# A change to a kernel

A Trainium2 kernel in raw Bass. Each change is traced through the code before it is run; then its result is given, and at the end why.

## The inputs

From the reference program:

~~~python
D_MODEL = 2048
BATCH = 1
SEQ = 256
DEPTH = 1
DEC_BATCH = 8
DEC_SEQ = 1
PAST_LEN = 1024
PAGE_SIZE = 128
A_HEADS = 8
A_DH = 128
A_W = A_HEADS * A_DH
MOBA_BLOCK = 256
MOBA_TOPK = 3
MOBA_Q_CHUNK = 32
T5_BUCKETS = 32
T5_MAX_DIST = 128
R_HEADS = 4
R_DK = 256
R_DV = 256
R_KW = R_HEADS * R_DK
R_VW = R_HEADS * R_DV
RET_CHUNK = 128
RET_ROPE_BASE = 10000.0
M_HEADS = 4
M_DH = 256
M_W = M_HEADS * M_DH
N_MEM = 256
D_FF = 5632
EPS = 1e-6
NEG_INF = -1e30
IN_SECTIONS = (A_W, A_W, A_W, R_KW, R_KW, R_VW, R_VW, M_W)
SPLIT_POINTS = tuple(int(s) for s in np.cumsum(IN_SECTIONS)[:-1])
IN_COLS = int(sum(IN_SECTIONS))
kernel_name = "hybrid_moba_retention_memory_decoder_step"
_drawn_inputs = setup_inputs
def setup_inputs(seed: int = 0) -> dict:
    key = jax.random.key(seed)
    ks = iter(jax.random.split(key, 48))
    n_pages = PAST_LEN // PAGE_SIZE
    used = DEC_BATCH * n_pages
    n_pool = used + used // 4
    def nrm(shape, scale):
        return jax.random.normal(next(ks), shape, jnp.float32) * scale
    def gain(shape):
        return 1.0 + nrm(shape, 0.05)
    page_table = jax.random.permutation(next(ks), n_pool)[:used].reshape(DEC_BATCH, n_pages).astype(jnp.int32)
    return {
        "x_prompt": nrm((BATCH, SEQ, D_MODEL), 1.0),
        "x_sample": nrm((DEC_BATCH, DEC_SEQ, D_MODEL), 1.0),
        "mem_prompt": nrm((BATCH, N_MEM, D_MODEL), 1.0),
        "cache_k": nrm((DEPTH, n_pool, PAGE_SIZE, A_HEADS, A_DH), 1.0),
        "cache_v": nrm((DEPTH, n_pool, PAGE_SIZE, A_HEADS, A_DH), 1.0),
        "cache_mem_k": nrm((DEPTH, DEC_BATCH, N_MEM, M_HEADS, M_DH), 1.0),
        "cache_mem_v": nrm((DEPTH, DEC_BATCH, N_MEM, M_HEADS, M_DH), 1.0),
        "state_ret": nrm((DEPTH, DEC_BATCH, R_HEADS, R_DK, R_DV), 0.1),
        "page_table": page_table,
        "t5_table": nrm((T5_BUCKETS, A_HEADS), 0.5),
        "ffn1_norm": gain((DEPTH, D_MODEL)),
        "ffn1_w1": nrm((DEPTH, D_MODEL, D_FF), D_MODEL ** -0.5),
        "ffn1_w3": nrm((DEPTH, D_MODEL, D_FF), D_MODEL ** -0.5),
        "ffn1_w2": nrm((DEPTH, D_FF, D_MODEL), D_FF ** -0.5),
        "mix_norm": gain((DEPTH, D_MODEL)),
        "mem_norm": gain((DEPTH, D_MODEL)),
        "w_in": nrm((DEPTH, D_MODEL, IN_COLS), D_MODEL ** -0.5),
        "w_mem_kv": nrm((DEPTH, D_MODEL, 2 * M_W), D_MODEL ** -0.5),
        "w_gate": nrm((DEPTH, D_MODEL, 3 * D_MODEL), D_MODEL ** -0.5),
        "b_gate": nrm((DEPTH, 3 * D_MODEL), 0.1),
        "w_br_moba": nrm((DEPTH, A_W, D_MODEL), A_W ** -0.5),
        "w_br_ret": nrm((DEPTH, R_VW, D_MODEL), R_VW ** -0.5),
        "w_br_mem": nrm((DEPTH, M_W, D_MODEL), M_W ** -0.5),
        "w_out": nrm((DEPTH, D_MODEL, D_MODEL), D_MODEL ** -0.5),
        "ffn2_norm": gain((DEPTH, D_MODEL)),
        "ffn2_w1": nrm((DEPTH, D_MODEL, D_FF), D_MODEL ** -0.5),
        "ffn2_w3": nrm((DEPTH, D_MODEL, D_FF), D_MODEL ** -0.5),
        "ffn2_w2": nrm((DEPTH, D_FF, D_MODEL), D_FF ** -0.5),
        "final_norm": gain((D_MODEL,)),
    }
def setup_inputs(seed=0):
    import zlib
    import numpy as np
    out = dict(_drawn_inputs(seed))
    spreads = {}
    factors = {'b_gate': 4.43, 'ffn2_norm': 3.003}
    for name, (base, spread) in spreads.items():
        noise = np.random.default_rng([zlib.crc32(name.encode()), seed]).standard_normal(out[name].shape)
        drawn = base * np.exp(spread * noise) if base else spread * noise
        out[name] = jnp.asarray(drawn.astype(out[name].dtype))
    for name, factor in factors.items():
        out[name] = (out[name] * factor).astype(out[name].dtype)
    return out
~~~

## The kernel

This version passes the check below. Parts that the changes do not touch are left out, as marked.

~~~python
import numpy as np
import concourse.bass as bass
import concourse.mybir as mybir
F32 = mybir.dt.float32
F32R = mybir.dt.float32r
I32 = mybir.dt.int32
ALU = mybir.AluOpType
ACT = mybir.ActivationFunctionType
AX = mybir.AxisListType
P = 128
D_MODEL, SEQ, DEC, PAST, PAGE = 2048, 256, 8, 1024, 128
A_HEADS, A_DH, MOBA_BLOCK, MOBA_TOPK, T5_BUCKETS, T5_MAX_DIST = 8, 128, 256, 3, 32, 128
R_HEADS, R_DK, R_DV, ROPE_BASE = 4, 256, 256, 10000.0
M_HEADS, M_DH, N_MEM = 4, 256, 256
BR_W = 1024
D_FF, EPS, NEG_INF = 5632, 1e-6, -1e30
N = SEQ + DEC
KT = D_MODEL // P
BT = BR_W // P
UK, UC = 8, 256
NPAGES = PAST // PAGE
N_BLOCKS = PAST // MOBA_BLOCK
HID = 16
FFN_BLOCKS = [(0, 16), (16, 16), (32, 12)]
B_MEM = 0
B_FFN1 = B_MEM + 2
FFN_BODIES = sum(n // 4 + 2 for _, n in FFN_BLOCKS)
B_IN = B_FFN1 + FFN_BODIES
B_IN_R, B_IN_M, B_IN_A = B_IN, B_IN + 4, B_IN + 5
B_GATE = B_IN + 8
B_OUT = B_GATE + 12
# ... lines 32 to 34 left out
C_QA, C_QR, C_QM = 0, 3 * BR_W, 7 * BR_W
GAMMA = [1.0 - 2.0 ** (-5 - h) for h in range(R_HEADS)]
def t5_bucket(n):
    exact = T5_BUCKETS // 2
    nf = np.maximum(n, 1).astype(np.float32)
    large = exact + (np.log(nf / exact) / np.float32(np.log(T5_MAX_DIST / exact))
                     * (T5_BUCKETS - exact)).astype(np.int32)
    return np.where(n < exact, n, np.minimum(large, T5_BUCKETS - 1))
def constants():
    half = R_DK // 2
    inv = (1.0 / (np.float32(ROPE_BASE) ** np.linspace(0.0, 1.0, half, dtype=np.float32))).astype(np.float32)
    pos = np.concatenate([np.arange(SEQ), np.full(DEC, PAST)]).astype(np.float32)
# ... lines 47 to 54 left out
    eye = np.eye(T5_BUCKETS, dtype=np.float32)
    return {
# ... lines 57 to 61 left out
        "bucket_prompt": np.ascontiguousarray(eye[:, t5_bucket(SEQ - 1 - np.arange(SEQ))]),
        "bucket_decode": np.ascontiguousarray(eye[:, t5_bucket(PAST - np.arange(PAST))]),
    }
def build(nc, d, o, sem, PS, block):
    base = -(-nc.sbuf_base // 64) * 64
    def at(name, shape, offset, dt=F32):
        return nc.alloc_sbuf_tensor_at(name, [P, *shape], dt, offset=base + offset)
# ... lines 69 to 73 left out
    A_SPLIT = A_RAW + 4 * UK * UC * 4
    A_EV = A_SPLIT + 4 * UK * UC * 4
    A_SMALL = A_EV + 8 * ROWT
    A_MID = A_SMALL + 2656
# ... lines 78 to 85 left out
    EV = at("EV", [8, N], A_EV)
# ... lines 87 to 94 left out
    ones = small("ones", [P])
    gT = small("gT", [P])
    rinv = small("rinv", [N])
    bias0 = small("bias0", [A_HEADS])
# ... lines 99 to 102 left out
    ptab = at("ptab", [DEC * NPAGES], A_MID + 33536, I32)
# ... lines 104 to 111 left out
    junk = at("junk", [D_MODEL], A_EV)
# ... lines 113 to 118 left out
    grow = at("grow", [P], A_EV)
    mkT0 = at("mkT0", [BT, N_MEM], A_MID)
    mvT0 = at("mvT0", [BT, N_MEM], A_MID + 8192)
    mkTok = at("mkTok", [2, BR_W], A_MID + 16384)
    mvTok0 = at("mvTok0", [2, BR_W], A_MID + 24576)
# ... lines 124 to 131 left out
    vrTok = at("vrTok", [2, BR_W], A_MID + 4 * T8)
# ... lines 133 to 136 left out
    vrS = at("vrS", [BR_W], HB + 2 * ROWT + 64)
    st = at("st", [2, 2, R_DV], HB + 2 * ROWT + 64)
    krTok = at("krTok", [2, BR_W], HB + 2 * ROWT + 64 + 4096)
    vB = at("vB", [2, BR_W], HB + 2 * ROWT + 64 + 4096)
# ... lines 141 to 144 left out
    sqb = at("sqb", [2, 2, SEQ], A_EV)
    attb = at("attb", [2, 2, SEQ], A_EV + 4096)
# ... lines 147 to 151 left out
    vaTok = at("vaTok", [2, BR_W], A_MID + 3 * T8)
    rows = at("rows", [3, BR_W], A_X)
    kaTok = at("kaTok", [2, BR_W], A_EV)
# ... lines 155 to 157 left out
    biasD = at("biasD", [NPAGES, A_HEADS], A_MID + 4 * T8 + 512)
    kvA = at("kvA", [V_RING, BR_W], A_MID)
    qBA = at("qBA", [2, BR_W], A_MID + 16384)
    orow = at("orow", [2, 2, P], A_EV + 4 * ROWT)
    DEC_A = A_MID + 24576
    Sb = at("Sb", [2, NPAGES, A_HEADS], A_EV + 4 * ROWT)
    accT = at("accT", [KT, N], A_X)
    omH = at("omH", [BT, N], HB, F32R)
    omL = at("omL", [BT, N], HB + T8, F32R)
    qmT = at("qmT", [BT, N], A_MID)
    mkT = at("mkT", [BT, N_MEM], A_MID + T8)
    mvTok = at("mvTok", [2, BR_W], A_MID + T8 + 8192)
    qmS = at("qmS", [BR_W], A_MID + T8 + 16384)
    kvM = at("kvM", [4, BR_W], A_MID + T8 + 20480)
    qBM = at("qBM", [2, BR_W], A_X)
# ... lines 173 to 182 stand in the diff
        g = where + 2 * w
        for k, n in enumerate(("mp", "mx", "se", "rd", "om", "eo", "t", "x1")):
            t[n] = at(f"{kind}_{n}", [DEC, heads], g + k * DEC * heads * 4)
        g += 8 * DEC * heads * 4
        t["oS"] = at(f"{kind}_oS", [BT, DEC], g)
        t["o2"] = at(f"{kind}_o2", [BT, DEC], g + 256)
        if kind == "A":
            t["gate"] = at("A_gate", [DEC, N_BLOCKS, heads], g + 512)
            t["excl"] = at("A_excl", [DEC, N_BLOCKS, heads], g + 1536)
            t["cmp"] = at("A_cmp", [DEC, heads], g + 2560)
        return t
# ... lines 194 to 200 stand in the diff
    pair_free = [sem(f"pair_free{p}") for p in range(2)]
    up_scaled, down_scaled, hid_hi, hid_ready = map(sem, ("up_scaled", "down_scaled", "hid_hi", "hid_ready"))
    gr_scaled, gate_scaled, merge_step = map(sem, ("gr_scaled", "gate_scaled", "merge_step"))
    sq_ready, sq_used, ms_ready, sqrt_ready, h_hi, h_ready = map(sem, (
        "sq_ready", "sq_used", "ms_ready", "sqrt_ready", "h_hi", "h_ready"))
    gain_turned, gain_set, mem_turned, mem_hi, mem_lo = map(sem, (
        "gain_turned", "gain_set", "mem_turned", "mem_hi", "mem_lo"))
    tok_sq, tok_ms, tok_sqrt, tok_diag, tok_ps, tok_r = map(sem, (
        "tok_sq", "tok_ms", "tok_sqrt", "tok_diag", "tok_ps", "tok_r"))
    x_turned, x_copied, kv_turned, kv_out = map(sem, ("x_turned", "x_copied", "kv_turned", "kv_out"))
# ... lines 211 to 216 left out
    gain_in, ident_in, rot_in, decay_in, t5_in, pt_in = map(sem, (
        "gain_in", "ident_in", "rot_in", "decay_in", "t5_in", "pt_in"))
    ones_set, mk_in = sem("ones_set"), sem("mk_in")
    stored = sem("stored")
    kept = sem("kept")
    turned, turn_out = sem("turned"), sem("turn_out")
    att_ps, att_sb, o_ps, o_sq, ms_ps, r_done, kd_ready, s_ps, s_out = map(sem, (
        "att_ps", "att_sb", "o_ps", "o_sq", "ms_ps", "r_done", "kd_ready", "s_ps", "s_out"))
    r_var, r_sqrt = sem("r_var"), sem("r_sqrt")
    st_sent = [sem(f"st_sent{p}") for p in range(2)]
    s_in = [sem(f"s_in{p}") for p in range(4)]
    vb_in = [sem(f"vb_in{p}") for p in range(2)]
    s_scaled, s_new, s_back = sem("s_scaled"), sem("s_new"), [
        sem(f"s_back{p}") for p in range(4)]
# ... lines 231 to 237 stand in the diff
    q_in = [sem(f"q_in{s}") for s in range(2)]
    qb_in = [sem(f"qb_in{s}") for s in range(2)]
    kq_ready = sem("kq_ready")
    gate_ps, sum_ps, d_sb, d_exp, d_max, d_maxall, d_logit = map(sem, (
        "gate_ps", "sum_ps", "d_sb", "d_exp", "d_max", "d_maxall", "d_logit"))
    own_ready, r_all_done, samp_sq, samp_ms, samp_var, samp_sqrt, m_done, a_done = map(sem, (
        "own_ready", "r_all_done", "samp_sq", "samp_ms", "samp_var", "samp_sqrt", "m_done", "a_done"))
    d_prob = sem("d_prob")
# ... lines 246 to 312 left out
    def sp_wide(sp, B, W, col, steps=(0, 1)):
# ... lines 314 to 335 left out
    def sp_gate_unit(sp, r, i, c, u):
        sp_unit_free(sp, i + (B_GATE + 4 * r), c, u)
# ... lines 338 to 346 left out
    def sp_page_number(sp, i, c, g):
        return sp.value_load(ptab[0:1, bass.ds(i * 2 * NPAGES + (c * NPAGES + g), 1)],
# ... lines 349 to 351 left out
        sp.wait_ge(kv_used[s], i4 + (DKA.base // 4 + 2 * c + g // 4))
        sp.dma_start(kvA[:, s, :], d["cache_k"][bass.ds(page, 1), :, :].rearrange("a p c -> (a p) c")
                     ).then_inc(page_full[s], 16)
    def sp_value_page(sp, page, k, g):
        s, _, used = v_slot(k, g)
        if used > 1:
            sp.wait_ge(kv_used[s], used - 1)
        sp.dma_start(kvA[:, s, :], d["cache_v"][bass.ds(page, 1), :, :].rearrange("a p c -> (a p) c")
                     ).then_inc(page_full[s], 16)
# ... lines 361 to 367 stand in the diff
            for c in range(2):
                sp.wait_ge(kv_used[3], i4 + (DKA.base // 4 + 2 * c - 2))
                sp.dma_start(qBA[:, c, :], scratch["qa"][bass.ds(i * 2 + c, 1), :].to_broadcast(
                    [P, BR_W])).then_inc(q_in[c], 16)
                for u in range(4):
                    nr, ni, n_c = (0, i, 1) if c == 0 else (1, 0, 0) if isinstance(i, int) else (0, i + 1, 0)
                    sp_unit_free(sp, ni + (B_GATE + 4 * nr), n_c, u)
                    pages = [sp_page_number(sp, i, c, 2 * u + j) for j in range(2)]
                    sp_gate_load(sp, nr, ni, n_c, u)
# ... lines 377 to 386 left out
        for k in range(DEC):
            for u in range(4):
                ni, n_c = (k // 2, 1) if k % 2 == 0 else (k // 2 + 1, 0)
                sp_unit_free(sp, B_GATE + 4 + ni, n_c, u)
                sp_gate_load(sp, *((1, ni) if ni < 4 else (2, 0)), n_c, u)
                for v in (8 * k + 2 * u + 4, 8 * k + 2 * u + 5):
                    if v < DEC * NPAGES:
# ... lines 394 to 410 left out
    def dve_split(dve, B, c, u, nk=UK, gate=False):
# ... lines 412 to 415 left out
    def nothing(*_):
        pass
    def split_body(split, eng, B, evac, nks=(8, 8, 8, 8), last=False, between=nothing):
        on_dve = split is dve_split
# ... lines 420 to 454 left out
    def pe_pair_free(pe, B, c, u):
        wait_count(pe, pair_free[u // 2], 2 * B + c)
    def pe_drained(pe, B):
        pe.wait_ge(pair_free[0], 2 * B)
        pe.wait_ge(pair_free[1], 2 * B)
    def pe_wide(pe, B, rhs, n=N, nk=UK, need=nothing, between=nothing):
# ... lines 461 to 472 left out
    def pe_ffn(pe, B0, which, first, sums):
        B, steps = B0, which * FFN_UPS
        for blk, (_, n) in enumerate(FFN_BLOCKS):
            if blk == 0:
                pe_wide(pe, B, (hH, hL), need=pe_h_needed(pe, 2 * which), between=first)
            with pe.Fori(1 if blk == 0 else 0, n // 4) as i:
                pe_wide(pe, i + B, (hH, hL))
            B += n // 4
            def hid_needed(slot):
                if slot < 2:
                    pe.wait_ge(hid_ready, steps + n // 4 * (slot + 1))
            if blk < 2:
                pe_wide(pe, B, (hidH, hidL), nk=n // 2, need=hid_needed)
                pe_wide(pe, B + 1, (hidH, hidL), nk=n // 2)
            else:
                pe_wide(pe, B, (hidH, hidL), nk=n // 2, need=hid_needed, between=lambda slot: sums(slot))
                pe_wide(pe, B + 1, (hidH, hidL), nk=n // 2, between=lambda slot: sums(8 + slot))
            B += 2
            steps += n // 2
    def pe_sums(pe, q, p):
        pe.wait_ge(sq_ready, 8 * q + p + 1)
        for k in range(2):
            last = nc.tensor.matmul(PS[:, 4, 0:N], ones[:, :], EV[:, 2 * (p % 4) + k, :],
                                    start=p == 0 and k == 0, stop=p == 7 and k == 1)
        last.then_inc(sq_used, 1)
    def pe_sums_between(pe, q):
        def between(slot):
            if slot % 2 and slot >= 3:
                pe_sums(pe, q, slot // 2 - 1)
        return between
    def pe_last_sum(pe, q):
        def between(slot):
            if slot == 0:
                pe_sums(pe, q, 7)
        return between
    def pe_gates(pe, r):
        def body(i):
            for c in range(2):
                B = i + (B_GATE + 4 * r)
# ... lines 512 to 537 left out
    def v_slot(k, g):
        v = NPAGES * k + g
        keys_full, keys_used = (DEC * NPAGES // 4, DKA.base // 4 + DEC * NPAGES // 4) if v % V_RING < 4 else (0, 0)
        return v % V_RING, 16 * (keys_full + v // V_RING + 1), keys_used + v // V_RING + 1
    def pe_value_page(pe, k, g):
        s, full, _ = v_slot(k, g)
        pe.wait_ge(page_full[s], full)
        for j in range(4):
            last = nc.tensor.matmul(PS[32 * j:32 * j + A_HEADS, row_bank(PAST_ROWS + k), 0:2 * P], DA["L"][:, k, g, :],
                                    kvA[:, s, 2 * j * P:2 * (j + 1) * P], start=g == 0, stop=g == NPAGES - 1)
# ... lines 548 to 552 left out
    def by_token(r):
        return r.unsqueeze(1).to_broadcast([P, 2, r.shape[1]])
    def ffn_evac_act(act, up0, i):
        def evac(B, c, pr):
            if pr == 0:
                act.wait_ge(up_scaled, i * 2 + (up0 + c + 1))
                nc.scalar.activation(EV[:, 2 * c:2 * c + 2, :], pair(0), ACT.Silu).then_inc(pair_free[0], 1)
        return evac
    def ffn_evac_dve(dve, up0, i):
        def evac(B, c, pr):
# ... lines 563 to 567 left out
            dve.wait_ge(pair_free[0], 2 * B + (c + 1))
            prod = EV[:, 4 + 2 * c:6 + 2 * c, :]
            nc.vector.tensor_tensor(prod, EV[:, 2 * c:2 * c + 2, :], pair(1), ALU.mult).then_inc(pair_free[1], 1)
            hi = hidH[:, bass.ds(i * 4 + 2 * c, 2), :]
            dve.wait_ge(pair_free[1], 2 * B + (c + 1))
# ... lines 573 to 577 left out
    def down_evac_dve(dve, down0, i):
        def evac(B, c, pr):
# ... lines 580 to 583 left out
            nc.vector.scalar_tensor_tensor(x2, pair(pr), 0.5, x2, ALU.mult, ALU.add).then_inc(pair_free[pr], 1)
        return evac
    def out_evac_dve(dve, i):
        def evac(B, c, pr):
            pair_made(dve, B, c, pr)
            x2 = xT[:, 8 * i + 4 * c + 2 * pr:8 * i + 4 * c + 2 * pr + 2, :]
            nc.vector.tensor_tensor(x2, pair(pr), x2, ALU.add).then_inc(pair_free[pr], 1)
        return evac
    def act_h_pair(act, q, g, p, B, c, pr):
        act.wait_ge(pair_free[pr], 2 * B + c + 1)
# ... lines 594 to 612 left out
    def dve_next_h(dve, q, g, i, add):
        def evac(B, c, pr):
            p = 4 * i + 2 * c + pr
            add(B, c, pr)
            if p:
                dve_h_lo(dve, q, g, p - 1)
        return evac
    def act_y_pair(act, p, B, c, pr):
        act.wait_ge(pair_free[pr], 2 * B + c + 1)
# ... lines 622 to 641 left out
    def pe_y(pe, p):
# ... lines 643 to 652 left out
        for k in range(2):
            for tt, (c0, n) in enumerate(((0, P), (P, P), (SEQ, DEC))):
                last = nc.tensor.matmul(PS[0:n, 4, tt:tt + 1], EV[:, 2 * (p % 4) + k, c0:c0 + n], ones[:, 0:1],
# ... lines 656 to 659 left out
        def between(slot):
            if slot % 2 and slot >= 3:
                pe_y(pe, slot // 2 - 1)
        return between
    FFN_UPS = 2 * sum(n // 4 for _, n in FFN_BLOCKS)
    def split_ffn(split, eng, B0, which, first, last_evac, last_between=lambda i: nothing):
        B, ups, downs = B0, which * FFN_UPS, which * 8 * len(FFN_BLOCKS)
        on_act = split is act_split
        up = ffn_evac_act if on_act else ffn_evac_dve
        for blk, (_, n) in enumerate(FFN_BLOCKS):
            if blk == 0:
                split_body(split, eng, B, up(eng, ups, 0), between=first)
            with eng.Fori(1 if blk == 0 else 0, n // 4) as i:
                split_body(split, eng, i + B, up(eng, ups, i))
            B += n // 4
            ups += n // 2
            for i in range(2):
                if blk < 2:
                    evac = nothing if on_act else down_evac_dve(eng, downs, i)
                else:
                    evac = last_evac(i, downs)
                split_body(split, eng, B + i, evac, last=which == 1 and blk == 2 and i == 1,
                           between=last_between(i) if blk == 2 and i == 1 else nothing)
            downs += 8
            B += 2
# ... lines 685 to 739 left out
    def pe_x_pair(pe, j):
        pe.wait_ge(x_in[j // 4], 16)
        if j >= 3:
            pe.wait_ge(x_copied, 1 + j - 2)
# ... lines 744 to 748 left out
    def act_x_samples(act):
        act.wait_ge(x_turned, 1)
        nc.scalar.activation(xT[:, :, SEQ:N], PS[:, 4, 0:KT * DEC].rearrange("p (a c) -> p a c", a=KT),
                             ACT.Copy).then_inc(x_copied, 1)
    def act_x_pair(act, j):
        act.wait_ge(x_turned, 2 + j)
        nc.scalar.activation(xT[:, 2 * j:2 * j + 2, 0:SEQ], PS[:, x_bank(j), :].rearrange("p (a c) -> p a c", a=2),
                             ACT.Copy).then_inc(x_copied, 1)
# ... lines 757 to 776 left out
    def pe_tok_rows(pe, n, bank, widths):
        pe.wait_ge(tok_diag, n + 1)
        for a, width in enumerate(widths):
            last = nc.tensor.matmul(PS[:, bank, a * P:a * P + width], ones[0:width, :], diag[0:width, a, 0:width],
                                    start=a == 0, stop=True, skip_group_check=True)
        last.then_inc(tok_ps, 1)
    def dve_tok_rows(dve, n, bank, out, width):
        dve.wait_ge(tok_ps, n + 1)
        nc.vector.tensor_copy(out, PS[:, bank, 0:width]).then_inc(tok_r, 1)
        dve.wait_ge(tok_r, n + 1)
# ... lines 787 to 789 left out
    def pe_kv_turn(pe, q):
        src, _, tt, g = kv_group(q)
        pe.wait_ge(pair_free[1], 2 * (q // 4) + g + 1)
        if q < 4:
            pe.wait_ge(x_copied, 9)
            pe.wait_ge(tok_r, 2)
        else:
            pe.wait_ge(kv_out, q - 3)
# ... lines 798 to 801 left out
    def act_kv_turn(act, q):
        _, dest, tt, g = kv_group(q)
        act.wait_ge(kv_turned, q + 1)
        nc.scalar.activation(dest[:, tt, g * 512:(g + 1) * 512], PS[:, 4 + q % 4, :], ACT.Copy).then_inc(kv_out, 1)
    def pe_retention(pe):
# ... lines 807 to 816 left out
        for h in range(R_HEADS):
# ... lines 818 to 837 left out
            for et in range(2):
                last = nc.tensor.matmul(PS[:, 5, 0:SEQ], ones[:, :], sqb[:, h % 2, et, :],
# ... lines 840 to 885 left out
    def sp_states(sp):
# ... lines 887 to 889 left out
        def load_v(b, p):
            sp.dma_start(vB[:, p % 2, :], scratch["vr"][bass.ds(b, 1), :].to_broadcast([P, BR_W])
# ... lines 892 to 897 left out
        sp.wait_ge(kept, 48)
# ... lines 899 to 970 left out
    KA = Kind("A", A_HEADS, 1, 1, True, qaT, kaT, vaTok, oaH, oaL, A_DH ** -0.5, M_HEADS)
# ... lines 972 to 1086 left out
    class Decode:
        def __init__(self, name, pages, heads, kv, qB, t, qscr, base, scale, oT, oL):
            self.name, self.pages, self.heads, self.kv, self.qB, self.t = name, pages, heads, kv, qB, t
            self.qscr, self.base, self.scale, self.oH, self.oL = qscr, base, scale, oT, oL
            self.dh = BR_W // heads
            self.et = self.dh // P
            self.q = 1 if name == "A" else 0
    DKM = Decode("M", 2, M_HEADS, kvM, qBM, DM, "qm", 0, M_DH ** -0.5, omH, omL)
    DKA = Decode("A", NPAGES, A_HEADS, kvA, qBA, DA, "qa", 2 * DEC * 2, A_DH ** -0.5, oaH, oaL)
    def sp_mem_pages(sp, values, i, p):
        K = DKM
        b = i * 2 + p
        if not values:
            wait_count(sp, kq_ready, i * 2 + (p - 1))
            sp.dma_start(K.qB[:, p, :], scratch[K.qscr][bass.ds(b, 1), :].to_broadcast([P, BR_W])
# ... lines 1102 to 1121 left out
        nc.vector.tensor_copy(K.t["S"][:, bass.ds(i * 2 + p, 1), :, :],
                              Sb[:, p:p + 1, 0:K.pages, 0:K.heads]).then_inc(kq_ready, 1)
    def dve_softmax(dve, link, K):
        t = K.t
        w = DEC * K.heads
        S, L = t["S"], t["L"]
        by = lambda x: x[:, :, :].unsqueeze(2).to_broadcast([P, DEC, K.pages, K.heads])
        if K.name == "A":
            dve.wait_ge(gate_ps, 1)
            g2 = PS[:, 0, 0:DEC * NPAGES * A_HEADS].rearrange("p (b n two h) -> p b n two h", b=DEC, two=2, h=A_HEADS)
# ... lines 1132 to 1150 left out
            for b in range(DEC):
                last = nc.vector.scalar_tensor_tensor(L[:, b, :, :], S[:, b, :, :], K.scale, biasD[:, :, :],
                                                      ALU.mult, ALU.add)
            link(last)
            for g in range(NPAGES):
                last = nc.vector.scalar_tensor_tensor(L[:, :, g, :], t["excl"][:, :, g * PAGE // MOBA_BLOCK, :],
                                                      NEG_INF, L[:, :, g, :], ALU.mult, ALU.add)
# ... lines 1158 to 1163 left out
        if K.name == "A":
            link(nc.vector.tensor_scalar(t["om"][:, :, :], PS[:, 1, 0:w].rearrange("p (h b) -> p b h", h=A_HEADS),
                                         K.scale, None, ALU.mult))
            link(nc.vector.tensor_tensor(t["om"][:, :, :], t["om"][:, :, :],
                                         bias0[:, :].unsqueeze(1).to_broadcast([P, DEC, A_HEADS]), ALU.add))
# ... lines 1169 to 1197 left out
    def pe_softmax(pe, K):
        w = DEC * K.heads
        if K.name == "A":
            pe.wait_ge(s_in_place, DEC)
            nc.tensor.matmul(PS[:, 1, 0:w], ones[:, :], own[:, :, :].rearrange("p h b -> p (h b)"),
                             start=True, stop=True)
            nc.tensor.matmul(PS[:, 0, 0:DEC * K.pages * K.heads], ones[:, :],
# ... lines 1205 to 1207 left out
        nc.tensor.matmul(PS[:, 3, 0:w], ones[:, :], K.t["se"][:, :, :].rearrange("p b h -> p (b h)"),
# ... lines 1209 to 1241 left out
    def scaled_evac(dve, dst, r, n=N):
        def evac(B, c, pr):
            pair_made(dve, B, c, pr)
            t = 4 * c + 2 * pr
            nc.vector.tensor_tensor(dst[:, t:t + 2, :], pair(pr, n), by_token(r), ALU.mult).then_inc(pair_free[pr], 1)
# ... lines 1247 to 1252 left out
    def silu_evac_act(act, dst):
        def evac(B, c, pr):
            act.wait_ge(gr_scaled, 2 * c + pr + 1)
            nc.scalar.activation(dst[:, 4 * c + 2 * pr:4 * c + 2 * pr + 2, :], pair(pr),
                                 ACT.Silu).then_inc(pair_free[pr], 1)
        return evac
    def rotate_evac(dve, n0, dst, scale):
        def evac(B, c, pr):
# ... lines 1261 to 1264 left out
            nc.vector.scalar_tensor_tensor(with_sin, pair(pr), scale, by_token(sinT[:, :]), ALU.mult,
                                           ALU.mult).then_inc(pair_free[pr], 1)
            dve.wait_ge(pair_free[pr], 2 * B + c + 1)
# ... lines 1268 to 1273 left out
    def gate_evac_act(act, i, r):
        def evac(B, c, pr):
# ... lines 1276 to 1281 left out
            last.then_inc(pair_free[0], 1)
        return evac
    def gate_evac_dve(dve, i, r):
        def evac(B, c, pr):
# ... lines 1286 to 1291 left out
            dve.wait_ge(pair_free[0], 2 * B + (c + 1))
            if r == 0:
                nc.vector.tensor_tensor(acc, gate, proj, ALU.mult).then_inc(pair_free[1], 1)
# ... lines 1295 to 1297 left out
            nc.vector.tensor_tensor(EV[:, 6:8, :], gate, proj, ALU.mult).then_inc(pair_free[1], 1)
            dve.wait_ge(pair_free[1], 2 * B + (c + 1))
# ... lines 1300 to 1308 left out
    def dve_page(dve, i, c, g):
# ... lines 1310 to 1315 left out
        for h in range(A_HEADS):
# ... lines 1317 to 1320 left out
        if g == NPAGES - 1:
            dve.wait_ge(kv_used[s], i * 4 + (n0 + 2 * c + 2))
            nc.vector.tensor_copy(DA["S"][:, bass.ds(i * 2 + c, 1), :, :], Sb[:, c:c + 1, :, :]
                                  ).then_inc(s_in_place, 1)
    def split_gates(split, eng, r):
        on_act = split is act_split
        def body(i):
            B = i + (B_GATE + 4 * r)
            evac = (gate_evac_act if on_act else gate_evac_dve)(eng, i, r)
            for c in range(2):
                nB, n_c = (B, 1) if c == 0 else (B + 1, 0)
                for j, (b, cc, u, nk) in enumerate(((B, c, 2, 4), (B, c, 3, 4), (nB, n_c, 0, UK), (nB, n_c, 1, UK))):
# ... lines 1333 to 1340 left out
                    if r == 1 and on_act and j == 3:
                        s, _, used = v_slot(2 * i + c, NPAGES - 1)
# ... lines 1343 to 1380 left out
    def dve_row_out(dve, n, out, pitch):
        dve.wait_ge(row_turned, n + 1)
        for et in range(2):
            c0 = et * (P + pitch)
            last = nc.vector.tensor_copy(out[:, et:BT:2, n % DEC:n % DEC + 1],
                                         PS[:, turn_bank(n), c0:c0 + 3 * (32 + 2 * pitch) + 1:32 + 2 * pitch].unsqueeze(2))
# ... lines 1387 to 1395 left out
    def pe_start_between(pe):
        def between(slot):
            if slot == 1:
                pe.wait_ge(mem_lo, 8)
                pe_tok_rows(pe, 0, 4, (P, P))
            if slot == 2:
                pe.wait_ge(tok_r, 1)
                pe_x_samples(pe)
                for j in range(3):
                    pe_x_pair(pe, j)
            if slot == 4:
                for j in range(3, 6):
                    pe_x_pair(pe, j)
            if slot == 6:
                pe_x_pair(pe, 6)
                pe_x_pair(pe, 7)
            if slot == 7:
# ... lines 1413 to 1418 stand in the diff
                act_x_samples(act)
                for j in range(3):
                    act_x_pair(act, j)
            if slot == 3:
                act.wait_ge(x_in[0], 16)
                act_tok_squares(act, xtok[:, 0, :], P, 2, (x_in[1], 16))
                act_tok_squares(act, xtok[:, 1, :], P, 3, (x_in[1], 16))
                act_tok_squares(act, stok[0:DEC, :], DEC, 4, (x_in[2], 16))
            if slot == 4:
                for j in range(3, 6):
                    act_x_pair(act, j)
                act_tok_root(act, 1, 2, 5)
            if slot == 5:
                act.wait_ge(x_copied, 4)
                for p in range(3):
                    act_h_hi(act, G_FFN1, p)
            if slot == 6:
                act_x_pair(act, 6)
                act_x_pair(act, 7)
                act.wait_ge(x_copied, 9)
                for p in range(3, 8):
                    act_h_hi(act, G_FFN1, p)
        return between
    def dve_start_between(dve, link):
        def between(slot):
            if slot == 0:
                dve_tok_rows(dve, 0, 4, rmem[:, :], N_MEM)
            if slot == 4:
                dve_tok_mean(dve, 1, 2, 5)
            if slot == 5:
                dve_tok_diag(dve, link, 1, 2, 5)
                for p in range(3):
                    dve_h_lo(dve, 0, G_FFN1, p)
            if slot == 6:
                for p in range(3, 8):
                    dve_h_lo(dve, 0, G_FFN1, p)
            if slot == 7:
                dve_tok_rows(dve, 1, 7, rinv[:, :], N)
        return between
    def kv_turn_between(turn_one, eng, q0, slots):
        def between(slot):
            if slot in slots:
                turn_one(eng, q0 + slots.index(slot))
        return between
    def dve_root_between(dve, link, q, then=nothing):
        def between(slot):
            if slot == 0:
                dve_mean(dve, q)
                dve_rinv(dve, link, q)
                then()
        return between
    def act_root_between(act, q):
        def between(slot):
            if slot == 0:
                act_root(act, q)
        return between
    def dve_last_lo_between(dve, q, g):
        def between(slot):
            if slot == 7:
                dve_h_lo(dve, q, g, 7)
# ... lines 1479 to 1484 left out
    def _(sp):
# ... lines 1486 to 1490 left out
        sp_wide(sp, 1, d["w_mem_kv"], BR_W)
        sp_ffn(sp, B_FFN1, d["ffn1_w1"], d["ffn1_w3"], d["ffn1_w2"])
        with sp.Fori(0, 4) as i:
            sp_wide(sp, i + B_IN_R, d["w_in"], i * BR_W + C_QR)
# ... lines 1495 to 1500 left out
        sp.wait_ge(kept, 64)
        for b in range(DEC):
            sp_mem_pages(sp, 0, b // 2, b % 2)
            if b >= 1:
                sp_wide_unit(sp, B_IN_A + (b + 3) // 8, d["w_in"], C_QA + BR_W * ((b + 3) // 8),
                             (b + 3) // 4 % 2, (b + 3) % 4)
        sp_wide_unit(sp, B_IN_A + 1, d["w_in"], C_QA + BR_W, 0, 3)
        first_apart(sp, DEC // 2, lambda i: [sp_mem_pages(sp, 1, i, p) for p in range(2)])
        sp_wide(sp, B_IN_A + 1, d["w_in"], C_QA + BR_W, steps=(1,))
        sp_wide(sp, B_IN_A + 2, d["w_in"], C_QA + 2 * BR_W)
        sp.wait_ge(pt_in, 16)
        sp_gates(sp)
        with sp.Fori(0, 2) as i:
            sp_wide(sp, i + B_OUT, d["w_out"], i * BR_W)
        sp_ffn(sp, B_FFN2, d["ffn2_w1"], d["ffn2_w3"], d["ffn2_w2"])
        sp.wait_ge(y_scaled, 1)
        sp.dma_start(o["y_prompt"][0:P, :], ytok[:, 0, :]).then_inc(y_sent, 16)
        sp.wait_ge(y_scaled, 2)
        sp.dma_start(o["y_sample"], ystok[0:DEC, :]).then_inc(y_sent, 16)
        sp.wait_ge(y_sent, 48)
    @block.gpsimd
# ... lines 1522 to 1534 stand in the diff
        pool.dma_start(cosT[:, :], d["cos"]).then_inc(rot_in, 16)
        pool.dma_start(sinT[:, :], d["sin"]).then_inc(rot_in, 16)
        pool.dma_start(kdecay[:, :, :], d["kdecay"]).then_inc(decay_in, 16)
        pool.dma_start(decay[:, :, :], d["decay"]).then_inc(decay_in, 16)
        pool.wait_ge(turn_out, turns_until("r"))
        pool.dma_start(scratch["vr"], vrS[0:DEC, :]).then_inc(kept, 16)
        pool.wait_ge(kept, 48)
        for h in range(R_HEADS):
            pool.wait_ge(s_out, h + 1)
            pool.dma_start(o["ret_state_prompt"][h].rearrange("(t p) e -> p t e", p=P),
                           st[:, h % 2, :, :]).then_inc(st_sent[h % 2], 16)
        pool.wait_ge(st_sent[0], 32)
        pool.wait_ge(st_sent[1], 32)
        pool.wait_ge(r_all_done, 1)
        pool.dma_start(mkT[:, :, :].rearrange("p a c -> p (a c)"), scratch["mkT"]).then_inc(mk_in, 16)
        pool.dma_start(mvTok[:, :, :], scratch["mv"].rearrange("(t p) c -> p t c", p=P)).then_inc(mk_in, 16)
        pool.wait_ge(turn_out, turns_until("m"))
        pool.dma_start(scratch["qm"], qmS[0:DEC, :]).then_inc(kept, 16)
        pool.wait_ge(kept, 64)
# ... lines 1554 to 1566 stand in the diff
        pool.dma_start(o["k_sample"], rows[0:DEC, 0, :]).then_inc(stored, 16)
        pool.dma_start(o["v_sample"], rows[0:DEC, 1, :]).then_inc(stored, 16)
        pool.dma_start(scratch["qa"], rows[0:DEC, 2, :]).then_inc(kept, 16)
        for h in range(A_HEADS):
            if h >= 2:
                pool.wait_ge(a_p, M_HEADS + h - 1)
            for it in range(2):
# ... lines 1574 to 1580 stand in the diff
        pool.dma_start(xT[:, :, :].rearrange("p a c -> p (a c)"), scratch["x"]).then_inc(x_back, 16)
        pool.wait_ge(x_back, 16)
    @block.tensor
    def _(pe):
        pe_start(pe)
# ... lines 1586 to 1592 stand in the diff
        pe_drained(pe, B_IN_M)
        pe.wait_ge(rot_done, 8)
        pe_turns(pe, "r")
        pe.wait_ge(turn_out, turns_until("r"))
        pe_retention(pe)
        pe.wait_ge(s_out, R_HEADS)
        pe_states(pe)
        pe.wait_ge(samp_sq, 1)
        for et in range(2):
            last = nc.tensor.matmul(PS[:, 5, 0:R_HEADS * DEC], ones[:, :],
# ... lines 1603 to 1608 left out
        pe.wait_ge(turn_out, turns_until("m"))
        pe.wait_ge(mk_in, 32)
        pe_attend(pe, KM)
        pe.wait_ge(a_lo, M_HEADS)
        pe_wide(pe, B_IN_A, (hH, hL))
        pe_drained(pe, B_IN_A + 1)
        pe_softmax(pe, DKM)
        pe_mem_values(pe)
        pe.wait_ge(m_done, 1)
# ... lines 1618 to 1630 stand in the diff
        pe_attend(pe, KA)
        pe.wait_ge(a_lo, M_HEADS + A_HEADS)
        pe_gates(pe, 0)
        pe_drained(pe, B_GATE + 4)
        pe_softmax(pe, DKA)
        pe_gates(pe, 1)
        pe_gates(pe, 2)
        def merged(slot):
            if slot < 2:
                pe.wait_ge(merge_step, 8 + 12 * (slot + 1))
        out_sums = pe_sums_between(pe, 1)
        pe_wide(pe, B_OUT, (mgH, mgL), need=merged, between=out_sums)
        pe_wide(pe, B_OUT + 1, (mgH, mgL), between=lambda slot: out_sums(8 + slot))
        pe_ffn(pe, B_FFN2, 1, pe_last_sum(pe, 1), pe_y_between(pe))
        pe_y(pe, 7)
    @block.scalar
    def _(act):
# ... lines 1648 to 1666 left out
        act_tok_squares(act, mtok[:, 1, :], P, 1, (mem_in[3], 16))
        act_tok_root(act, 0, 0, 2)
        split_body(act_split, act, 0, nothing, between=act_start_between(act))
        split_body(act_split, act, 1, nothing, between=kv_turn_between(act_kv_turn, act, 0, (3, 4, 5, 6)))
        split_ffn(act_split, act, B_FFN1, 0, kv_turn_between(act_kv_turn, act, 4, (3, 4, 5, 6)),
                  lambda i, downs: act_next_h(act, 1, G_MIX, i))
        split_body(act_split, act, B_IN_R, nothing, between=act_root_between(act, 0))
        split_body(act_split, act, B_IN_R + 1, nothing)
        split_body(act_split, act, B_IN_R + 2, nothing)
# ... lines 1676 to 1681 stand in the diff
        act_states(act)
        act.wait_ge(samp_var, 1)
        nc.scalar.activation(rt[:, 0:R_HEADS * DEC], rs[:, 0:R_HEADS * DEC], ACT.Sqrt).then_inc(samp_sqrt, 1)
        act.wait_ge(r_all_done, 1)
        split_body(act_split, act, B_IN_M, nothing)
        act_turns(act, "m")
        act_attend(act, KM)
        split_body(act_split, act, B_IN_A, nothing)
        act_softmax(act, DKM)
        act_mem_values(act)
        act.wait_ge(m_done, 1)
# ... lines 1693 to 1699 stand in the diff
        split_gates(act_split, act, 0)
        act_softmax(act, DKA)
        split_gates(act_split, act, 1)
        split_gates(act_split, act, 2)
        for i in range(2):
            split_body(act_split, act, B_OUT + i, act_next_h(act, 2, G_FFN2, i))
        split_ffn(act_split, act, B_FFN2, 1, act_root_between(act, 1), lambda i, downs: act_y(act, i))
        act_y_out(act, 7)
# ... lines 1708 to 1715 left out
    def _(dve):
        link = Link(dve, dve_link)
        for j in range(4):
            dve_mem_lo(dve, j)
        dve_split(dve, 0, 0, 0)
        for j in range(4, 8):
            dve_mem_lo(dve, j)
        dve_split(dve, 0, 0, 1)
        dve_tok_mean(dve, 0, 0, 2)
# ... lines 1725 to 1734 stand in the diff
        split_body(dve_split, dve, B_IN_R + 2, scaled_evac(dve, vrT, rinv[:, :]))
        split_body(dve_split, dve, B_IN_R + 3, silu_evac_dve(dve))
        dve.wait_ge(decay_in, 32)
        dve.wait_ge(turn_out, turns_until("r"))
        dve_retention(dve, link)
        dve_states(dve)
        dve.wait_ge(row_out, DEC)
        states_away(dve)
# ... lines 1743 to 1757 left out
        split_body(dve_split, dve, B_IN_M, scaled_evac(dve, qmT, rinv[:, :]))
        dve_attend(dve, link, KM)
        split_body(dve_split, dve, B_IN_A, scaled_evac(dve, qaT, rinv[:, :]), between=lambda b: dve_mem_scores(dve, b // 2, b % 2))
        dve.wait_ge(kq_ready, DEC)
        dve_softmax(dve, link, DKM)
        dve_zero_rows(dve, MEM_ROWS)
        dve_mem_values(dve)
        dve.wait_ge(row_out, 2 * DEC)
# ... lines 1766 to 1784 stand in the diff
        dve.wait_ge(row_out, 3 * DEC)
        dve_decode_out(dve, link, DKA, a_done)
        split_gates(dve_split, dve, 2)
        dve.wait_ge(x_back, 16)
        for i in range(2):
            split_body(dve_split, dve, B_OUT + i, dve_next_h(dve, 2, G_FFN2, i, out_evac_dve(dve, i)),
                       between=dve_last_lo_between(dve, 2, G_FFN2) if i else nothing)
        split_ffn(dve_split, dve, B_FFN2, 1, dve_root_between(dve, link, 1),
                  lambda i, downs: down_evac_dve(dve, downs, i))
# ... lines 1794 to 1804 left out
_INS = {
    "x_prompt": (SEQ, D_MODEL), "x_sample": (DEC, D_MODEL), "mem_prompt": (N_MEM, D_MODEL),
    "cache_k": (-1, PAGE, BR_W), "cache_v": (-1, PAGE, BR_W),
    "cache_mem_k": (DEC, N_MEM, BR_W), "cache_mem_v": (DEC, N_MEM, BR_W),
    "state_ret": (DEC, R_HEADS, R_DK, R_DV), "page_table": (1, DEC * NPAGES), "t5_table": (T5_BUCKETS, A_HEADS),
    "ffn1_norm": (D_MODEL,), "ffn1_w1": (D_MODEL, D_FF), "ffn1_w3": (D_MODEL, D_FF), "ffn1_w2": (D_FF, D_MODEL),
    "mix_norm": (D_MODEL,), "mem_norm": (D_MODEL,), "w_in": (D_MODEL, 8 * BR_W), "w_mem_kv": (D_MODEL, 2 * BR_W),
    "w_gate": (D_MODEL, 3 * D_MODEL), "b_gate": (3 * D_MODEL,), "w_br_moba": (BR_W, D_MODEL),
    "w_br_ret": (BR_W, D_MODEL), "w_br_mem": (BR_W, D_MODEL), "w_out": (D_MODEL, D_MODEL),
# ... lines 1814 to 1816 left out
_OUTS = {
    "y_prompt": ((SEQ, D_MODEL), (1, SEQ, D_MODEL)), "y_sample": ((DEC, D_MODEL), (DEC, 1, D_MODEL)),
    "k_prompt": ((SEQ, BR_W), (1, 1, SEQ, A_HEADS, A_DH)), "v_prompt": ((SEQ, BR_W), (1, 1, SEQ, A_HEADS, A_DH)),
    "mem_k_prompt": ((N_MEM, BR_W), (1, 1, N_MEM, M_HEADS, M_DH)),
    "mem_v_prompt": ((N_MEM, BR_W), (1, 1, N_MEM, M_HEADS, M_DH)),
    "ret_state_prompt": ((R_HEADS, R_DK, R_DV), (1, 1, R_HEADS, R_DK, R_DV)),
    "k_sample": ((DEC, BR_W), (1, DEC, 1, A_HEADS, A_DH)), "v_sample": ((DEC, BR_W), (1, DEC, 1, A_HEADS, A_DH)),
# ... lines 1824 to 1836 left out
        PS = ctx.enter_context(nc.psum_tensor("PS", [P, 8, 512], F32))
# ... lines 1838 to 1841 left out
~~~

## The check

Each version is built for the chip and then run in the instruction-level simulator with its race detector on. The run must end, and the outputs must be finite and agree with the reference within bounds. A version can fail by a data race, a semaphore race, a deadlock, NaN or inf, wrong values, a read of memory that it has not written, or a refusal by the build. The simulator fills memory that was never written with NaN and refuses most reads of bytes that still belong to an earlier tile.

## Change 1, to the kernel above

~~~diff
--- before.py
+++ after.py
@@ -173,10 +173,12 @@
     mgH = at("mgH", [KT, N], A_MID, F32R)
     mgL = at("mgL", [KT, N], A_MID + KT * ROWT, F32R)
     assert A_MID + 34816 + 2 * T8 <= nc.sbuf_usable_end - base
-    t5w = at("t5w", [A_HEADS], A_EV)
-    bkp = at("bkp", [SEQ], A_EV + 64)
-    bkd = at("bkd", [PAST], A_EV + 1088)
-    t5row = at("t5row", [2 * SEQ], A_EV + 5184)
+    T5 = A_MID + 32768
+    t5w = at("t5w", [A_HEADS], T5)
+    bkp = at("bkp", [SEQ], T5 + 64)
+    bkd = at("bkd", [PAST], T5 + 1088)
+    t5row = at("t5row", [2 * SEQ], T5 + 5184)
+    biasD0 = at("biasD0", [NPAGES * A_HEADS], T5 + 7232)
     def dec_tiles(kind, where, pages, heads):
         w = DEC * pages * heads * 4
         t = {n: at(f"{kind}_{n}", [DEC, pages, heads], where + k * w) for k, n in enumerate(("S", "L"))}
@@ -194,7 +196,7 @@
     DA = dec_tiles("A", DEC_A, NPAGES, A_HEADS)
     DM = dec_tiles("M", A_EV, 2, M_HEADS)
     scratch = {n: nc.dram_tensor(f"scratch_{n}", list(s), F32, kind="Internal").ap() for n, s in {
-        "t5": (A_HEADS, P, 2 * SEQ), "qa": (DEC, BR_W), "vr": (DEC, BR_W), "qm": (DEC, BR_W),
+        "t5": (A_HEADS, P, 2 * SEQ), "qa": (DEC, BR_W), "vr": (DEC, BR_W), "qm": (DEC, BR_W), "biasD": (P, NPAGES * A_HEADS),
         "mkT": (P, BT * N_MEM), "mv": (N_MEM, BR_W), "x": (P, KT * N)}.items()}
     raw_full = [sem(f"raw_full{u}") for u in range(4)]
     hi_ready, split_ready, unit_used = sem("hi_ready"), sem("split_ready"), sem("unit_used")
@@ -231,7 +233,7 @@
     a_s, a_p, a_max, a_exp, a_norm, a_pt, a_ptc, a_o, a_hi, a_lo = map(sem, (
         "a_s", "a_p", "a_max", "a_exp", "a_norm", "a_pt", "a_ptc", "a_o", "a_hi", "a_lo"))
     bias_in = [sem(f"bias_in{p}") for p in range(2)]
-    t5_ps, t5_ready = sem("t5_ps"), sem("t5_ready")
+    t5_ps, t5_ready, t5_kept = sem("t5_ps"), sem("t5_ready"), sem("t5_kept")
     kv_full = [sem(f"kv_full{s}") for s in range(4)]
     kv_used = [sem(f"kv_used{s}") for s in range(V_RING)]
     page_full = [sem(f"page_full{s}") for s in range(V_RING)]
@@ -361,7 +363,7 @@
     def sp_gates(sp):
         for u in range(4):
             sp_gate_unit(sp, 0, 0, 0, u)
-        sp.wait_ge(kept, 96)
+        sp.wait_ge(kept, 80)
         sp.wait_ge(a_lo, A_HEADS + M_HEADS)
         def body(i):
             i4 = i * 4 if isinstance(i, int) else sp.snap(i * 4)
@@ -1413,6 +1415,33 @@
                 pe.wait_ge(x_copied, 7)
                 pe_tok_rows(pe, 1, 7, (P, P, DEC))
         return between
+    def pe_t5(pe):
+        pe.wait_ge(t5_in, 48)
+        pe.wait_ge(kv_out, 6)
+        nc.tensor.matmul(PS[0:A_HEADS, 5, 0:SEQ], t5w[0:T5_BUCKETS, :], bkp[0:T5_BUCKETS, :], start=True, stop=True)
+        for g in range(NPAGES):
+            nc.tensor.matmul(PS[:, 4, A_HEADS * g:A_HEADS * (g + 1)], bkd[0:T5_BUCKETS, g * P:(g + 1) * P],
+                             t5w[0:T5_BUCKETS, :], start=True, stop=True)
+        nc.tensor.matmul(PS[:, 4, 64:64 + A_HEADS], ones[0:1, :], t5w[0:1, :],
+                         start=True, stop=True).then_inc(t5_ps, 1)
+    def dve_t5(dve):
+        dve.wait_ge(t5_ps, 1)
+        nc.vector.memset(t5row[0:A_HEADS, SEQ:2 * SEQ], NEG_INF)
+        nc.vector.tensor_copy(biasD0[:, :], PS[:, 4, 0:64])
+        nc.vector.tensor_copy(bias0[:, :], PS[:, 4, 64:64 + A_HEADS])
+        nc.vector.tensor_copy(t5row[0:A_HEADS, 0:SEQ], PS[0:A_HEADS, 5, 0:SEQ]).then_inc(t5_ready, 1)
+    def pe_first_between(pe):
+        kv_turns = kv_turn_between(pe_kv_turn, pe, 4, (3, 4, 5, 6))
+        def between(slot):
+            kv_turns(slot)
+            if slot == 7:
+                pe_t5(pe)
+        return between
+    def dve_first_between(dve):
+        def between(slot):
+            if slot == 7:
+                dve_t5(dve)
+        return between
     def act_start_between(act):
         def between(slot):
             if slot == 2:
@@ -1522,13 +1551,23 @@
     def _(pool):
         nc.gpsimd.memset(tsum[:, :, :], 1.0)
         nc.gpsimd.memset(ones[:, :], 1.0).then_inc(ones_set, 1)
+        pool.wait_ge(x_copied, 9)
+        pool.wait_ge(tok_r, 2)
+        pool.dma_start(t5w[0:T5_BUCKETS, :], d["t5_table"]).then_inc(t5_in, 16)
+        pool.dma_start(bkp[0:T5_BUCKETS, :], d["bucket_prompt"]).then_inc(t5_in, 16)
+        pool.dma_start(bkd[0:T5_BUCKETS, :], d["bucket_decode"]).then_inc(t5_in, 16)
         pool.wait_ge(kv_out, 8)
         pool.dma_start(o["mem_k_prompt"].rearrange("(t p) c -> p t c", p=P), mkTok[:, :, :]).then_inc(stored, 16)
         pool.dma_start(o["mem_v_prompt"].rearrange("(t p) c -> p t c", p=P), mvTok0[:, :, :]).then_inc(stored, 16)
         pool.dma_start(scratch["mv"].rearrange("(t p) c -> p t c", p=P), mvTok0[:, :, :]).then_inc(kept, 16)
         pool.dma_start(scratch["mkT"], mkT0[:, :, :].rearrange("p a c -> p (a c)")).then_inc(kept, 16)
+        pool.wait_ge(t5_ready, 1)
+        pool.dma_start(scratch["t5"], t5row[0:A_HEADS, :].unsqueeze(1).to_broadcast([A_HEADS, P, 2 * SEQ])
+                       ).then_inc(t5_kept, 16)
+        pool.dma_start(scratch["biasD"], biasD0[:, :]).then_inc(t5_kept, 16)
         pool.wait_ge(kept, 32)
         pool.wait_ge(stored, 32)
+        pool.wait_ge(t5_kept, 32)
         pool.wait_ge(pair_free[0], 2 * B_IN)
         pool.wait_ge(pair_free[1], 2 * B_IN)
         pool.dma_start(scratch["x"], xT[:, :, :].rearrange("p a c -> p (a c)")).then_inc(x_kept, 16)
@@ -1554,13 +1593,7 @@
         pool_softmax(pool, DKM)
         pool.wait_ge(m_done, 1)
         pool.dma_start(ptab[0:1, :], d["page_table"]).then_inc(pt_in, 16)
-        pool.dma_start(t5w[0:T5_BUCKETS, :], d["t5_table"]).then_inc(t5_in, 16)
-        pool.dma_start(bkp[0:T5_BUCKETS, :], d["bucket_prompt"]).then_inc(t5_in, 16)
-        pool.dma_start(bkd[0:T5_BUCKETS, :], d["bucket_decode"]).then_inc(t5_in, 16)
-        pool.wait_ge(t5_ready, 1)
-        pool.dma_start(scratch["t5"], t5row[0:A_HEADS, :].unsqueeze(1).to_broadcast([A_HEADS, P, 2 * SEQ])
-                       ).then_inc(kept, 16)
-        pool.wait_ge(kept, 80)
+        pool.dma_start(biasD[:, :, :].rearrange("p g h -> p (g h)"), scratch["biasD"]).then_inc(t5_in, 16)
         pool.wait_ge(turn_out, turns_until("a"))
         pool.dma_start(o["v_prompt"].rearrange("(t p) c -> p t c", p=P), vaTok[:, :, :]).then_inc(stored, 16)
         pool.dma_start(o["k_prompt"].rearrange("(t p) c -> p t c", p=P), kaTok[:, :, :]).then_inc(stored, 16)
@@ -1574,7 +1607,7 @@
                 diag = bass.AP(tensor=scratch["t5"].tensor, offset=h * P * 2 * SEQ + SEQ - 1 - it * P,
                                ap=[[2 * SEQ - 1, P], [1, SEQ]])
                 pool.dma_start(bias[:, h % 2, it, :], diag).then_inc(bias_in[h % 2], 16)
-        pool.wait_ge(kept, 96)
+        pool.wait_ge(kept, 80)
         pool.wait_ge(stored, 96)
         pool_softmax(pool, DKA)
         pool.wait_ge(merge_step, 8 + 3 * 8)
@@ -1586,7 +1619,7 @@
         pe.wait_ge(ones_set, 1)
         pe_wide(pe, 0, (memH, memL), N_MEM, need=lambda slot: pe_mem_needed(pe, slot), between=pe_start_between(pe))
         pe_wide(pe, 1, (memH, memL), N_MEM, between=kv_turn_between(pe_kv_turn, pe, 0, (3, 4, 5, 6)))
-        pe_ffn(pe, B_FFN1, 0, kv_turn_between(pe_kv_turn, pe, 4, (3, 4, 5, 6)), pe_sums_between(pe, 0))
+        pe_ffn(pe, B_FFN1, 0, pe_first_between(pe), pe_sums_between(pe, 0))
         pe_wide(pe, B_IN_R, (hH, hL), need=pe_h_needed(pe, 1), between=pe_last_sum(pe, 0))
         with pe.Fori(1, 4) as i:
             pe_wide(pe, i + B_IN_R, (hH, hL))
@@ -1618,13 +1651,6 @@
         with pe.Fori(1, 3) as i:
             pe_wide(pe, i + B_IN_A, (hH, hL))
         pe_drained(pe, B_GATE)
-        pe.wait_ge(t5_in, 48)
-        nc.tensor.matmul(PS[0:A_HEADS, 3, 0:SEQ], t5w[0:T5_BUCKETS, :], bkp[0:T5_BUCKETS, :], start=True, stop=True)
-        for g in range(NPAGES):
-            nc.tensor.matmul(PS[:, 2, A_HEADS * g:A_HEADS * (g + 1)], bkd[0:T5_BUCKETS, g * P:(g + 1) * P],
-                             t5w[0:T5_BUCKETS, :], start=True, stop=True)
-        nc.tensor.matmul(PS[:, 2, 64:64 + A_HEADS], ones[0:1, :], t5w[0:1, :],
-                         start=True, stop=True).then_inc(t5_ps, 1)
         pe_turns(pe, "a")
         pe.wait_ge(turn_out, turns_until("a"))
         pe.wait_ge(own_ready, 1)
@@ -1676,6 +1702,7 @@
         split_body(act_split, act, B_IN_R + 3, silu_evac_act(act, grT))
         act.wait_ge(stored, 32)
         act.wait_ge(kept, 32)
+        act.wait_ge(t5_kept, 32)
         act_turns(act, "r")
         act.wait_ge(kept, 48)
         act_retention(act)
@@ -1693,7 +1720,6 @@
         states_away(act)
         split_body(act_split, act, B_IN_A + 1, nothing)
         split_body(act_split, act, B_IN_A + 2, nothing)
-        act.wait_ge(kept, 80)
         act.wait_ge(x_kept, 16)
         act_turns(act, "a")
         act_attend(act, KA)
@@ -1725,10 +1751,11 @@
         dve_tok_diag(dve, link, 0, 0, 2)
         split_body(dve_split, dve, 0, scaled_evac(dve, mkT0, rmem[:, :], N_MEM), between=dve_start_between(dve, link))
         split_body(dve_split, dve, 1, scaled_evac(dve, mvT0, rmem[:, :], N_MEM))
-        split_ffn(dve_split, dve, B_FFN1, 0, nothing, lambda i, downs: dve_next_h(
+        split_ffn(dve_split, dve, B_FFN1, 0, dve_first_between(dve), lambda i, downs: dve_next_h(
             dve, 1, G_MIX, i, down_evac_dve(dve, downs, i)), lambda i: dve_last_lo_between(dve, 1, G_MIX))
         dve.wait_ge(stored, 32)
         dve.wait_ge(kept, 32)
+        dve.wait_ge(t5_kept, 32)
         split_body(dve_split, dve, B_IN_R, rotate_evac(dve, 0, qrT, 1.0),
                    between=dve_root_between(dve, link, 0, lambda: dve_rotations(dve, link)))
         split_body(dve_split, dve, B_IN_R + 1, rotate_evac(dve, 4, krT, R_DK ** -0.5))
@@ -1766,19 +1793,15 @@
         dve_decode_out(dve, link, DKM, m_done)
         for k, dst in ((1, kaT), (2, vaT)):
             split_body(dve_split, dve, B_IN_A + k, scaled_evac(dve, dst, rinv[:, :]))
-        dve.wait_ge(t5_ps, 1)
-        nc.vector.memset(t5row[0:A_HEADS, SEQ:2 * SEQ], NEG_INF)
-        nc.vector.tensor_copy(biasD[:, :, :].rearrange("p g h -> p (g h)"), PS[:, 2, 0:64])
-        nc.vector.tensor_copy(bias0[:, :], PS[:, 2, 64:64 + A_HEADS])
-        nc.vector.tensor_copy(t5row[0:A_HEADS, 0:SEQ], PS[0:A_HEADS, 3, 0:SEQ]).then_inc(t5_ready, 1)
         nc.vector.tensor_copy(vaS[:, :, :], vaT[:, :, SEQ:N])
         nc.vector.tensor_tensor(own[:, :, :], qaT[:, :, SEQ:N], kaT[:, :, SEQ:N], ALU.mult).then_inc(own_ready, 1)
-        dve.wait_ge(kept, 96)
+        dve.wait_ge(kept, 80)
         dve.wait_ge(stored, 96)
         dve_attend(dve, link, KA)
         dve.wait_ge(x_kept, 16)
         split_gates(dve_split, dve, 0)
         dve.wait_ge(s_in_place, DEC)
+        dve.wait_ge(t5_in, 64)
         dve_softmax(dve, link, DKA)
         dve_zero_rows(dve, PAST_ROWS)
         split_gates(dve_split, dve, 1)
~~~

### Trace

1. Hunks in order.
- Layout: `t5w`, `bkp`, `bkd`, `t5row` move from `A_EV` to `T5 = A_MID + 32768`; new `biasD0`.
- New DRAM scratch `biasD` of (P, 64), and new semaphore `t5_kept`.
- `sp_gates`: `kept` 96 becomes 80.
- New `pe_t5` and `dve_t5` with between-wrappers, in PSUM banks 4 and 5.
- Pool: early table loads, two stores on `t5_kept`, a reload of `biasD` on `t5_in`, old block removed, `kept` 96 becomes 80.
- PE: `pe_first_between` in FFN1; old matmuls in banks 2 and 3 removed.
- ACT: `t5_kept` wait added, `kept, 80` removed.
- DVE: `dve_first_between`, `t5_kept` 32, old copies removed, `kept` 80, `t5_in` 64.

2. Bytes from `A_MID`: `t5w` 32768, `bkp` 32832..33856, `bkd` 33856..37952, `t5row` 37952..40000, `biasD0` 40000..40256. The printed assert covers 34816 + 2*8448 = 51712, so the space exists. In the memory phase `mkT0`, `mvT0`, `mkTok`, `mvTok0` fill 0..32768 exactly, so `T5` starts where they end.

3. Does an FFN1 buffer lie on `T5`? The addresses of `hidH`, `hidL`, `memH`, `memL`, `xtok`, `rmem` are left out. The `mkTok`/`mvTok0` stores may be in flight while `hidH` is written, since DVE waits `stored, 32` only after `split_ffn`; so `hidH` cannot be in 0..32768. Known sizes add up: xT 16896, h pair 33792, hid pair 33792, raw 32768, split 32768, EV 8448, small 2656, mid 51712; total 212832, against about 212992 usable. That fits a hid region separate from A_MID, though it does not prove it.

4. The Pool loads follow `x_copied, 9` and `tok_r, 2`. `x_copied` is 1 for samples plus 8 pairs, and `tok_r` 2 comes from `dve_tok_rows(dve, 1, 7, ...)` in body 0, slot 7. So the turns and squares of `xtok` and `stok` are complete. `memH`, `memL` and `rmem` are still read in body 1; a residence on `T5` would be a race, and the deciding lines are left out.

5. PSUM. Turns q = 4..7 use banks `4 + q % 4` = 4, 5, 6, 7 at slots 3..6. `pe_t5` at slot 7 waits `kv_out, 6`: q = 4 gives 5 and q = 5 gives 6, so ACT has copied out banks 4 and 5. ACT may still read 6 and 7, which are different banks. The bank-4 groups each carry `start=True`; the Trainium skill's PSUM page says that this clears bits and not data, and no group accumulates, so earlier columns survive. PE writes land in issue order, so `t5_ps` on the last matmul covers all ten.

6. Next writer of bank 4: `pe_sums` at the end of FFN1, behind `sq_ready`. Its EV producers belong to `act_h_pair`, which waits `pair_free`, incremented by DVE's down evacuations long after `dve_t5` on the strict FIFO Vector queue. Ordered, subject to the left-out body of `act_h_pair`.

7. Deadlock at slot 7? PE needs `t5_in` 48 (Pool, fed by body 0) and `kv_out` 6 (ACT slot 4). DVE waits `t5_ps, 1` at its slot 7. Body 0 already has this shape: `pe_tok_rows(pe, 1, 7, ...)` at PE slot 7 and `dve_tok_rows(dve, 1, 7, ...)`, waiting `tok_ps` 2, at DVE slot 7. The helper is the same, so the order of a slot's split before its between carries over. Pool's next wait, `kv_out, 8`, comes from ACT slot 6, needing only turns that PE issues before slot 7. `pe_ffn` and `split_ffn` both run this body unrolled with `first`, once. No cycle.

8. Producer to DMA: `t5_ready` sits on DVE's last copy; the memset of columns 256..511 and the `biasD0` copy precede it on the same FIFO. All of `t5row[0:8]` and all 64 columns of `biasD0` are written. `t5_kept` receives two DMAs and every waiter asks 32, the full total. Pool passes 32 before it can later read either scratch, so the reload and the diagonal bias loads read landed data.

9. Reuse of `T5` in retention. `vrTok` at 33792..41984 covers `bkd`, `t5row`, `biasD0`. It is written by `act_turns(act, "r")`, after ACT's `t5_kept, 32`. Could ACT's earlier `silu_evac_act` into `grT` be early? It waits `gr_scaled`, produced by DVE in body B_IN_R + 3, after DVE's own `t5_kept, 32`. Pool's `cosT`, `sinT` and decay loads follow its own wait, and `sp_states` waits `kept, 48`, whose third increment Pool issues later. Closed.

10. `biasD` at 34304..34560 is now written after `m_done`. `kvM` spans 28928..45312, so the target overlaps slot 1 of the memory ring. Is `kvM` still read? DVE's scores precede `m_done` in its queue; `pe_mem_values` feeds the rows whose turns give `row_out` 16, which DVE waits for before `dve_decode_out(..., m_done)`. Reads are over. Neighbours: `vaTok` ends at 33536 and `ptab` occupies 33536..33792, both below 34304. `mgL` ends at 33792 and DEC_A's tiles end at 33536. The value lives until the softmax.

11. Read of `biasD`: `dve.wait_ge(t5_in, 64)` stands before `dve_softmax(dve, link, DKA)`. The count is 3*16 + 16 = 64. The fourth increment comes after `m_done`, which is after PE's wait for 48, so no mixed increments meet that wait. `bias0` comes from `small` and is now written earlier; its printed reader is the same softmax on DVE, later in queue order.

12. `kept` now counts mv 16, mkT 32, vr 48, qm 64, qa 80. The printed waits are 32, 48, 64, 80; none asks 96. `sp_gates`, Pool and DVE wait 80, which is the qa store. Any `kept` wait in left-out lines cannot be counted.

13. Removed `act.wait_ge(kept, 80)`: it protected `t5row` at A_EV+5184 from `kaTok` at A_EV. That data moved. Does it also protect `qmS` at 24832..28928 from `vaTok` at 25344? `kept, 64` is waited by Pool and by SP before `sp_mem_pages`; the loads it releases feed the scores, then `m_done`, and ACT waits `m_done`. The DM tiles on A_EV also end by `m_done`. Closed.

14. Removed Pool `t5_ready` and `kept, 80` waits: they also held Pool until DVE was past the three IN_A bodies. `turn_out, turns_until("a")` now does so, because PE's `pe_drained(pe, B_GATE)` precedes `pe_turns(pe, "a")`. PE's removed matmuls leave banks 2 and 3 drained before the turns. Diagonal `bias` loads follow that same wait, so their target is not filled earlier.

15. Operand legality: Vector reads PSUM with one tensor input and fp32 outputs to SBUF; DMAs touch only SBUF and DRAM; matmul shapes match the old ones. The refused forms do not appear.

16. Forecast: pass. The riskiest access is the early Pool load into `T5`, during body 1, closed for the token tiles by `x_copied, 9` and `tok_r, 2`; later overlaps close by `t5_kept, 32`. The remaining risk is a left-out tile such as `rmem` or `memL` on `T5`, which would give a data race.

Verdict before the run: it passes the check (chance of passing: 77 in 100).

### Result

The version failed with a data race.

~~~text
RaceCondition: Single-core race (core 0)
READ(vaT_114) without proper synchronization with prior op WRITE(vaT_114) which is DVE instruction #849, but this READ is only synchronized with DVE instructions through #847.
Prior Instruction I-21197 : DVE TensorTensor wait:S[unit_used]>=216 out=[dt.float32@vaT_114_set+1584:[[2112, 128], [1, 528]]] in=[dt.float32@PS_set+1024:[[4096, 128], [512, 2], [1, 264]], dt.float32@rinv_62_set:[[264, 128], [0, 2], [1, 264]]] op=AluOpType.mult  update:S[pair_free1]++1
Current Instruction I-21200 : DVE TensorCopy out=[dt.float32@vaS_119_set:[[64, 128], [1, 64]]] in=[dt.float32@vaT_114_set+256:[[2112, 128], [264, 8], [1, 8]]] 
~~~

## Trying a fix

DVE #849 writes `vaT` at element offset 1584 = 6 * 264, tiles 6 and 7: c = 1, pr = 1 of body B_IN_A + 2, incrementing `pair_free1`. The current instruction, I-21200, copies the sample columns of all eight tiles into `vaS`, while DVE is only synchronized through #847. The change removed `dve.wait_ge(t5_ps, 1)` there. That wait also covered this read: PE raised `t5_ps` after `pe_drained(pe, B_GATE)`, hence after both pairs reached 2 * B_GATE. `t5_ps` now comes in FFN1 and proves nothing here. Queue order does not make a Vector write visible to the next Vector read. DVE itself must wait for both pairs, before `vaS`; the same place covers `qaT` and `kaT` in the `own` product, which likewise lost the wait.

~~~diff
--- before.py
+++ after.py
@@ -1794,4 +1794,6 @@
         for k, dst in ((1, kaT), (2, vaT)):
             split_body(dve_split, dve, B_IN_A + k, scaled_evac(dve, dst, rinv[:, :]))
+        dve.wait_ge(pair_free[0], 2 * B_GATE)
+        dve.wait_ge(pair_free[1], 2 * B_GATE)
         nc.vector.tensor_copy(vaS[:, :, :], vaT[:, :, SEQ:N])
         nc.vector.tensor_tensor(own[:, :, :], qaT[:, :, SEQ:N], kaT[:, :, SEQ:N], ALU.mult).then_inc(own_ready, 1)
~~~

Bodies before B_GATE give each pair two increments, so 2 * B_GATE covers every `vaT` and `kaT` write; `pe_drained(pe, B_GATE)` already reaches the same counts. No deadlock arises, because the increments need nothing later in DVE's queue. Gate increments follow PE's wait for `own_ready`, hence these waits, so no semaphore race is added. A later fault hidden so far, around the `biasD` reload or the removed `kept` wait, remains the main risk. Chance of passing: 88 in 100.

The patched version passed the check.

The run confirms that the patched version passes; it was not run on a chip. The two waits cure the fault and keep the whole change. They give up issuing the `vaS` copy before the last evacuations complete. Neither wait was tested alone. `qaT` and `kaT` lost this wait but were likely still ordered, through `pe_pair_free` and the left-out `pair_made`. No other printed place needs mending.

## Why change 1 failed

The Trainium skill's VectorE page gives the rule: queue order and the DRAIN do not make a same-engine read-after-write safe. Before the change, DVE's wait for PE's `t5_ps`, raised behind `pe_drained(pe, B_GATE)`, protected these reads.

A chip could be harmed: that page measured a `tensor_copy` of a just-written tile's tail reading its last columns stale. This exact pair is not run on a chip, and one intervening DVE op could hide it.

The trace in hindsight. Step 14 went wrong by omission. It weighed the removed Pool waits and PE matmuls, but no step asked what the removed `dve.wait_ge(t5_ps, 1)` had protected for the lines left behind it. Step 1 lists only "old copies removed" for that place and leaves the deleted wait out, and so step 16's forecast, with a left-out tile on `T5` as the remaining risk, was wrong.

Step 11 closes the DVE's own read of `bias0` with "later in queue order". That reason is insufficient, though the read is ordered: `t5_ready` is raised by a later copy in the same queue, Pool waits for it before the `t5_kept` stores, and DVE waits `t5_kept, 32` long before the softmax. Steps 6, 8 and 10 are a different case: there another engine waits for the increment of a later DVE instruction, and the patched version keeps those chains unchanged.

Step 9's order for `cosT` and `sinT`, the counts in step 12 and the byte offsets in steps 2 and 10 hold on recount.

To carry over. When a block that opens with a wait is moved away, check every later access on that engine that stays behind: the wait may have been the only proof that earlier work had completed, the engine's own writes included.
